# A change to a kernel

A Trainium2 kernel in Tile. Each change is traced through the code before it is run; then its result is given, and at the end why.

## The inputs

From the reference program:

~~~python
D_MODEL = 1024
BATCH = 1
SEQ = 1024
DEPTH = 2
CTX_LEN = 256
GRID_W = 64
Q_BLOCK = 128
ROPE_BASE = 10000.0
EPS = 1e-6
GQA_HEADS = 8
GQA_KV_HEADS = 2
GQA_HEAD_DIM = 64
MLA_HEADS = 8
MLA_Q_RANK = 256
MLA_KV_RANK = 128
MLA_NOPE_DIM = 64
MLA_ROPE_DIM = 32
MLA_V_DIM = 64
ATTN_WIDTH = GQA_HEADS * GQA_HEAD_DIM + MLA_HEADS * MLA_V_DIM
ATTN_SPLITS = (GQA_HEADS * GQA_HEAD_DIM, GQA_KV_HEADS * GQA_HEAD_DIM, GQA_KV_HEADS * GQA_HEAD_DIM,
               MLA_Q_RANK, MLA_KV_RANK, MLA_ROPE_DIM, ATTN_WIDTH)
ATTN_IN = (GQA_HEADS + 2 * GQA_KV_HEADS) * GQA_HEAD_DIM + MLA_Q_RANK + MLA_KV_RANK + MLA_ROPE_DIM + ATTN_WIDTH
HY_WIDTH = D_MODEL
HY_ORDER = 2
HY_SHORT = 3
HY_BANDS = 16
HY_EMB = 1 + 2 * HY_BANDS
HY_FFN = 64
HY_FAST_DECAY = 0.3
HY_SLOW_DECAY = 1.5
HY_DECAY_TARGET = 1e-2
kernel_name = "hybrid_gqa_mla_hyena_prefix_dit"
~~~

The reference program's inputs, by name, type and shape:

~~~text
x: float32 [1, 1024, 1024]
c: float32 [1, 1024]
ctx: float32 [1, 256, 1024]
c_ctx: float32 [1024]
ada_w: float32 [2, 1024, 3072]
ada_b: float32 [2, 3072]
norm_w: float32 [2, 1024]
attn_w_in: float32 [1, 1024, 2208]
attn_q_norm: float32 [1, 64]
attn_k_norm: float32 [1, 64]
mla_q_norm: float32 [1, 256]
mla_kv_norm: float32 [1, 128]
mla_w_uq: float32 [1, 256, 768]
mla_w_ukv: float32 [1, 128, 1024]
attn_w_out: float32 [1, 1024, 1024]
hy_w_in: float32 [1, 1024, 4096]
hy_conv_w: float32 [1, 3, 3072]
hy_conv_b: float32 [1, 3072]
hy_ffn_w1: float32 [1, 33, 64]
hy_ffn_b1: float32 [1, 64]
hy_ffn_w2: float32 [1, 64, 64]
hy_ffn_b2: float32 [1, 64]
hy_ffn_w3: float32 [1, 64, 4096]
hy_ffn_b3: float32 [1, 4096]
hy_freq: float32 [1, 64]
hy_skip: float32 [1, 2, 1024]
hy_w_out: float32 [1, 1024, 1024]
final_norm_w: float32 [1024]
~~~

## The kernel

This version passes the check below. Parts that the changes do not touch are left out, as marked.

~~~python
from collections import deque
from contextlib import ExitStack
import numpy as np
import concourse.bass as bass
import concourse.tile as tile
from concourse import mybir
F32 = mybir.dt.float32
F32R = mybir.dt.float32r
AF = mybir.ActivationFunctionType
ALU = mybir.AluOpType
AX = mybir.AxisListType
PSUM = bass.MemoryType.PSUM
DRAM = bass.MemoryType.DRAM
P = 128
D = 1024
T = 1024
NT = 8
NC = 2
NK = 8
KEYS = 1280
EPS = 1e-6
SC_A = 64.0 ** -0.5
SC_M = 96.0 ** -0.5
PI_IN = 3.1415925
C1 = 6.28125
C2 = 0.0019350051879882812
# ... lines 27 to 32 stand in the diff
    def __init__(self):
        self.now = 0.0
# ... lines 35 to 41 stand in the diff
            r = next(s[2])
        except StopIteration:
            self.live.remove(s)
            return
        if callable(r):
            s[4] = r
            s[3] = self.now
# ... lines 49 to 54 stand in the diff
                if s[4] is not None and s[4]():
                    s[4] = None
                    s[3] = max(s[3], self.now)
            ok = [s for s in self.live if s[4] is None]
            if not ok:
# ... lines 60 to 66 stand in the diff
    nc.tensor.matmul(ps, lh, rh, start=start, stop=False)
    nc.tensor.matmul(ps, lh, rl, start=False, stop=False)
    nc.tensor.matmul(ps, ll, rh, start=False, stop=stop)
def f(ap):
    return ap.bitcast(F32)
def backbone(tc, I, out, dbg=None):
    nc = tc.nc
    es = ExitStack()
    def pool(name, side="left", **k):
        return tc.tile_pool(name=name, bufs=1, side=side, reuse_waits="tile", **k)
    def dump(name, ap):
        if dbg is not None and name in dbg:
            nc.sync.dma_start(dbg[name], ap)
    psum = es.enter_context(tc.tile_pool(name="psum", bufs=1, space=PSUM))
    dram = es.enter_context(tc.tile_pool(name="dram", bufs=1, space=DRAM))
    cp = es.enter_context(pool("const"))
    cnt = [0]
    def nm(s):
        cnt[0] += 1
        return f"{s}_{cnt[0]}"
    def pw():
        return psum.tile([P, 1024], F32, tag="w", bufs=2, name=nm("pw"))
    banks = deque(["t0", "t1", "c", "v"])
    def bank(t):
        return psum.tile([P, 512], F32, tag=t, bufs=1, name=nm("pq"))
    def pq():
        t = banks.popleft()
        banks.append(t)
        return bank(t)
    def staged(cost, write, read, delay=EV):
        got = []
        def claim():
            if banks:
                got.append(banks.popleft())
            return bool(got)
# ... lines 102 to 108 stand in the diff
    Kd = dram.tile([2, NT, P, 2048], F32, tag="Kd", name="Kd")
    zd = dram.tile([NT, P, T], F32, tag="zd", name="zd")
    gbd = dram.tile([2, D], F32, tag="gbd", name="gbd")
    ident = cp.tile([P, P], F32, tag="ident", name="ident")
    ones = cp.tile([P, P], F32, tag="ones", name="ones")
    nc.vector.memset(ones, 1.0)
    eps = cp.tile([P, 1], F32, tag="eps", name="eps")
    nc.vector.memset(eps, EPS)
    def colvec(pl, src, n, name):
        t = pl.tile([P, n], F32, tag=name, name=name)
        nc.scalar.dma_start(t, src.rearrange("(k p) -> p k", p=P))
        return t
    def rstd_of(pl, ssq, n, d, name):
        s = pl.tile([P, n], F32, tag="rs_s", bufs=3, name=nm(name))
        nc.scalar.activation(s, ssq, AF.Sqrt, bias=eps, scale=1.0 / d)
        r = pl.tile([P, n], F32, tag="rs_r", bufs=4, name=nm(name))
        nc.vector.reciprocal(r, s)
        return r
    ada = {}
    done = set()
    S = Streams()
    def ada_layer(pl, layer, who, bufs):
        w = I["ada_w"][layer].rearrange("(p k) n -> p k n", k=NK)
        bT = pl.tile([P, 2, NK], F32, tag="adab", bufs=1, name=nm("adab"))
        for i in range(2):
            nc.sync.dma_start(bT[:, i], I["ada_b"][layer, i * D:(i + 1) * D].rearrange("(k p) -> p k", p=P))
        ps = psum.tile([P, 512], F32, tag="c", bufs=1, name=nm("pada"))
        wts = []
# ... lines 137 to 143 stand in the diff
        yield 0, 2.5
        for j in range(2 * NK):
            load()
            for i in range(2):
                r_ = 64 * (j % 2) + 32 * i
# ... lines 149 to 155 stand in the diff
        for j in range(4):
            nc.tensor.transpose(ps[:, j * P:(j + 1) * P], row[:, j * P:(j + 1) * P], ident)
        pv = ps.rearrange("p (j i r) -> p i j r", i=4, r=32)
        yield 0.43, 0.3
        for r, n_ in enumerate(who):
            sh = cp.tile([P, NK], F32, tag=f"sh{n_}{layer}", name=f"sh{n_}{layer}")
            nc.vector.tensor_tensor(sh.rearrange("p (i j) -> p i j", j=4), pv[:, 0:2, :, r],
                                    bT[:, 0].rearrange("p (i j) -> p i j", j=4), ALU.add)
            sc = cp.tile([P, NK], F32, tag=f"sc{n_}{layer}", name=f"sc{n_}{layer}")
            nc.vector.tensor_tensor(sc.rearrange("p (i j) -> p i j", j=4), pv[:, 2:4, :, r],
                                    bT[:, 1].rearrange("p (i j) -> p i j", j=4), ALU.add)
            nc.vector.scalar_tensor_tensor(sc, sc, 1.0, nwT[layer], ALU.add, ALU.mult)
            ada[n_, layer, "shift"], ada[n_, layer, "scale"] = sh, sc
        done.add(("ada", layer))
    def ada_gate(pl, layer, bufs):
        w = I["ada_w"][layer].rearrange("(p k) n -> p k n", k=NK)
        ps = psum.tile([P, 512], F32, tag="c", bufs=1, name=nm("pada"))
        wts = []
# ... lines 174 to 180 stand in the diff
        yield 0, 2.5
        for k in range(NK):
            load()
            for i in range(2):
# ... lines 185 to 191 stand in the diff
        for i in range(2):
            r_ = slice(32 * i, 32 * i + 1)
            nc.vector.tensor_tensor(gb[r_], ps[r_], gb[r_], ALU.add)
            nc.sync.dma_start(gbd[layer:layer + 1, 512 * i:512 * i + 512], gb[r_])
    def modulate_T(pl, xr, hi, lo, t0, A, S):
        n = len(xr)
        W = n * P
        for k in range(NK):
            ps = pq()
            for i, t in enumerate(xr):
                nc.tensor.transpose(ps[:, i * P:(i + 1) * P], t[:, k * P:(k + 1) * P], ident)
            hv = hi[:, k, t0:t0 + W]
            nc.scalar.activation(hv, ps[:, :W], AF.Identity, bias=S[:, k:k + 1], scale=A[:, k:k + 1])
            raw = pl.tile([P, W], F32, tag="mraw", bufs=2, name=nm("mraw"))
            nc.vector.tensor_scalar(raw, ps[:, :W], A[:, k:k + 1], S[:, k:k + 1], ALU.mult, ALU.add)
            nc.gpsimd.tensor_tensor(lo[:, k, t0:t0 + W], raw, f(hv), ALU.subtract)
    def sum_sq(pl, xt, bufs=3):
        ssq = pl.tile([P, 1], F32, tag="ssq", bufs=4, name=nm("ssq"))
        xr = pl.tile([P, D], F32, tag="xr", bufs=bufs, name=nm("xr"))
        nc.scalar.activation(xr, xt, AF.Square, accum_out=ssq)
        return xr, rstd_of(pl, ssq, 1, D, "rx")
    def normalise(pl, xt, bufs=3):
        xr, r = sum_sq(pl, xt, bufs)
        nc.gpsimd.tensor_scalar(xr, xt, r, 0.0, ALU.mult, ALU.add)
        return xr
    ph = ExitStack()
    hp = ph.enter_context(pool("h", "right"))
    h0h = hp.tile([P, NK, T], F32R, tag="h0h", name="h0h")
    h0l = hp.tile([P, NK, T], F32R, tag="h0l", name="h0l")
    phx = ExitStack()
    hxp = phx.enter_context(pool("hx", "right"))
    hxh = hxp.tile([P, NK, 256], F32R, tag="hxh", name="hxh")
    hxl = hxp.tile([P, NK, 256], F32R, tag="hxl", name="hxl")
    ENG = {mybir.EngineType.PE, mybir.EngineType.Activation, mybir.EngineType.DVE, mybir.EngineType.Pool}
# ... lines 226 to 232 stand in the diff
    Hl = fp.tile([P, 16, P], F32R, tag="Hl", name="Hl")
    ind = fp.tile([34, P], F32R, tag="ind", name="ind")
    FKc = fp.tile([P, P], F32, tag="FK", name="FKc")
    FBk = fp.tile([P, 16, P], F32, tag="FBk", name="FBk")
    tng = fp.tile([P, 16], F32, tag="tng", name="tng")
    CB = 256
    b4s = [fp.tile([34, CB], F32R, tag=f"b4{i}", name=f"b4{i}") for i in range(2)]
    coef = {}
    def coefs(p):
        if p >= NT:
            return
        c = slice(p * P, p * P + P)
        w3v = I["hy_ffn_w3"][0].rearrange("k (o d c) -> d k o c", o=2, d=2)
        w3r = fp.tile([P, CB], F32, tag="w3r", bufs=1, name=nm("w3r"))
        for h in range(2):
            nc.sync.dma_start(w3r[64 * h:64 * h + 64, :].rearrange("k (o c) -> k o c", o=2), w3v[h][:, :, c])
        b3r = fp.tile([2, CB], F32, tag="b3r", bufs=1, name=nm("b3r"))
        nc.sync.dma_start(b3r.rearrange("d (o c) -> d o c", o=2), I["hy_ffn_b3"][0].rearrange("(o d c) -> d o c", o=2, d=2)[:, :, c])
        dl = fp.tile([P, P], F32, tag="dlt", bufs=2, name=nm("dlt"))
        nc.sync.dma_start(dl, I["absd"][c].partition_broadcast(P))
        coef[p] = [w3r, b3r, dl]
    def split_coefs(p):
        w3r, b3r, dl = coef[p]
        w3h = fp.tile([P, CB], F32R, tag="w3h", bufs=2, name=nm("w3h"))
        w3l = fp.tile([P, CB], F32R, tag="w3l", bufs=2, name=nm("w3l"))
        nc.scalar.copy(w3h, w3r)
        nc.gpsimd.tensor_tensor(w3l, w3r, f(w3h), ALU.subtract)
        b4 = b4s[p % 2]
        if p < 2:
            nc.vector.memset(f(b4), 0.0)
# ... lines 263 to 269 stand in the diff
        nc.sync.dma_start(emb, I["emb"])
        w1 = mp.tile([33, 64], F32, tag="w1", name="w1")
        nc.sync.dma_start(w1, I["hy_ffn_w1"][0])
        w2 = mp.tile([P, 64], F32, tag="w2", name="w2")
        fr = mp.tile([P, 1], F32, tag="fr", name="fr")
        b1 = mp.tile([P, 1], F32, tag="b1", name="b1")
        b2 = mp.tile([P, 1], F32, tag="b2", name="b2")
        hs = (slice(0, 64), slice(64, 128))
        for t, n_ in ((b1, "hy_ffn_b1"), (fr, "hy_freq")):
            for h in hs:
# ... lines 280 to 282 left out
        for h in hs:
            nc.sync.dma_start(w2[h, :], I["hy_ffn_w2"][0])
            nc.sync.dma_start(b2[h, :], I["hy_ffn_b2"].rearrange("a p -> p a"))
        coefs(0)
        nc.sync.dma_start(tng, I["tneg"])
        indr = mp.tile([34, P], F32, tag="indr", name="indr")
        nc.sync.dma_start(indr, I["ind"])
        nc.sync.dma_start(FKc, I["FK"])
        nc.sync.dma_start(ident, I["ident"])
# ... lines 292 to 301 stand in the diff
            k = mp.tile([P, 512], F32, tag="sk", bufs=2, name=nm("sk"))
            nc.vector.tensor_scalar(k, a, 1.0 / (2 * np.pi), MAGIC, ALU.mult, ALU.add)
            nc.vector.tensor_scalar(k, k, MAGIC, 0.0, ALU.subtract, ALU.add)
            for c in (C1, C2, C3):
# ... lines 306 to 509 stand in the diff
        nc.sync.dma_start(dbg["Kd"], Kd)
    ck_es = ExitStack()
    ckp = ck_es.enter_context(pool("ck"))
    ckh = ckp.tile([P, KEYS], F32R, tag="ckh", name="ckh")
    ckl = ckp.tile([P, KEYS], F32R, tag="ckl", name="ckl")
    kpe = ckp.tile([P, KEYS], F32R, tag="kpe", name="kpe")
    gt_es = ExitStack()
    gtp = gt_es.enter_context(pool("gate"))
    gT = gtp.tile([P, NK, T], F32, tag="gT", name="gT")
    pp_es = ExitStack()
    pp = pp_es.enter_context(pool("pout"))
    NKT = NC + NT
    pA = pp.tile([P, NKT, 288], F32, tag="pA", name="pA")
    pB = pp.tile([P, NKT, 128], F32, tag="pB", name="pB")
    pC = pp.tile([P, NT, 256], F32, tag="pC", name="pC")
    pD = pp.tile([P, NT, 512], F32, tag="pD", name="pD")
# ... lines 526 to 531 left out
    def evac(dst, src):
        flip[0] ^= 1
        if flip[0]:
            nc.scalar.copy(dst, src)
        else:
            nc.vector.tensor_copy(dst, src)
    def banks4():
        flip[0] ^= 1
        if flip[0]:
            return [pq() for _ in range(4)]
        return [ps[:, c:c + 512] for ps in (pw(), pw()) for c in (0, 512)]
    wp_es = [None, None]
    halves = {}
    def load_half(ci, hf):
        w, cols, _ = chunks[ci]
        if hf == 0 and ci == 0:
            wp_es[0] = ExitStack()
            wp_es[1] = wp_es[0].enter_context(pool("wa"))
        wp = wp_es[1]
        W = 320
        wh = wp.tile([P, 4, W], F32R, tag="wh", bufs=3, name=nm("wh"))
        wl = wp.tile([P, 4, W], F32R, tag="wl", bufs=3, name=nm("wl"))
        for k in range(4):
# ... lines 555 to 557 left out
            nc.scalar.copy(wh[:, k, :w], r[:, :w])
            nc.gpsimd.tensor_tensor(wl[:, k, :w], r[:, :w], f(wh[:, k, :w]), ALU.subtract)
        halves[ci, hf] = (wh, wl)
    def in_chunks():
        load_half(0, 0)
        load_half(0, 1)
        for ci in range(4):
            w, _, outs = chunks[ci]
            tiles = ([("x", t) for t in range(NC)] if ci < 2 else []) + [("l", t) for t in range(NT)]
# ... lines 567 to 569 left out
            for gi, g in enumerate(groups):
                bk = banks4()
                for hf in range(2):
# ... lines 573 to 575 left out
                    for (who, t), ps in zip(g, bk):
                        hh, hl = (hxh, hxl) if who == "x" else (h0h, h0l)
                        for k in range(4):
                            c = slice(t * P, (t + 1) * P)
                            mm3(nc, ps[:, :w], hh[:, 4 * hf + k, c], hl[:, 4 * hf + k, c], wh[:, k, :w], wl[:, k, :w],
                                hf == 0 and k == 0, hf == 1 and k == 3)
                        if hf == 1:
                            for dst, c0, at, n in outs:
                                if dst is pC and who == "x":
                                    continue
                                tt = t + NC if dst in (pA, pB) and who == "l" else t
                                evac(dst[:, tt, c0:c0 + n], ps[:, at:at + n])
                        yield 12 * w / 2400, 0
            if ci == 1:
                phx.close()
            done.add(("chunk", ci))
        wp_es[0].close()
        yield from gates()
    def gates():
        with pool("wg") as wp:
            wt = {}
            def load(i):
                if i < 8:
                    r = wp.tile([P, NK, P], F32, tag="wr", bufs=2, name=nm("wr"))
                    nc.sync.dma_start(r, win[:, :, 1184 + i * P:1184 + (i + 1) * P])
                    wh = wp.tile([P, NK, P], F32R, tag="wh", bufs=2, name=nm("wh"))
                    wl = wp.tile([P, NK, P], F32R, tag="wl", bufs=2, name=nm("wl"))
                    nc.scalar.copy(wh, r)
                    nc.gpsimd.tensor_tensor(wl, r, f(wh), ALU.subtract)
                    wt[i] = wh, wl
            load(0)
            for i in range(8):
                load(i + 1)
                wh, wl = wt.pop(i)
                ps = pw()
                for hf in range(2):
                    c = slice(hf * 512, (hf + 1) * 512)
                    for k in range(NK):
                        mm3(nc, ps[:, c], wh[:, k], wl[:, k], h0h[:, k, c], h0l[:, k, c], k == 0, k == NK - 1)
# ... lines 615 to 618 left out
    rp_es = ExitStack()
    tabs = {}
    def rope(rp, dst, x, n, h, C_, S_, hq):
        w = 4 * hq
        t1 = rp.tile([P, 1280], F32, tag="rt1", bufs=1, name=nm("rt1"))[:, :n * h * w].rearrange("p (t h e) -> p t h e", h=h, e=w)
        t2 = rp.tile([P, 1024], F32, tag="rt2", bufs=1, name=nm("rt2"))[:, :n * h * w].rearrange("p (t h e) -> p t h e", h=h, e=w)
        for hf in range(2):
            b_ = 2 * hq * hf
            for a_ in range(2):
                o_ = slice(b_ + a_ * hq, b_ + (a_ + 1) * hq)
                i_ = slice(b_ + (1 - a_) * hq, b_ + (2 - a_) * hq)
                nc.gpsimd.tensor_tensor(t2[:, :, :, o_], x[:, :, :, i_], S_[:, :, o_].unsqueeze(2).to_broadcast([P, n, h, hq]), ALU.mult)
        nc.vector.tensor_tensor(t1, x, C_.unsqueeze(2).to_broadcast([P, n, h, w]), ALU.mult)
        nc.vector.tensor_tensor(dst, t1, t2, ALU.add)
    def sumsq(rp, ss, x, m, d):
        sq = rp.tile([P, 1280], F32, tag="rt1", bufs=1, name=nm("hsq"))[:, :m * d].rearrange("p (m e) -> p m e", e=d)
        nc.scalar.activation(sq.rearrange("p m e -> p (m e)") if len(x.shape) == 2 else sq, x, AF.Square)
        nc.vector.tensor_reduce(ss, sq, AX.X, ALU.add)
    def elementwise():
        yield lambda: ("chunk", 1) in done
        rp = rp_es.enter_context(pool("rope", "right"))
        cs = rp.tile([P, 2, NT, 64], F32, tag="cs", name="cs")
        nc.sync.dma_start(cs[:, 0], I["cosA"])
        nc.sync.dma_start(cs[:, 1], I["sinA"])
        csK = rp.tile([P, 2, NT, 32], F32, tag="csK", name="csK")
# ... lines 644 to 654 left out
        tbk = rp.tile([P, 2, NT, 64], F32, tag="tbk", name="tbk")
        for a_ in range(2):
            nc.gpsimd.tensor_tensor(tbk[:, a_], cs[:, a_], wvs["k"][:, a_:a_ + 1].to_broadcast([P, NT, 64]), ALU.mult)
# ... lines 658 to 719 left out
    def latents():
        yield lambda: "ckv" in done and ("chunk", 3) in done
        yield 0, 2.0
        for t0, t1 in KB3:
            c = slice(t0 * P, t1 * P)
            W = (t1 - t0) * P
# ... lines 726 to 733 left out
        for t0, t1 in KB3:
            c = slice(t0 * P, t1 * P)
            W = (t1 - t0) * P
# ... lines 737 to 745 left out
    with tc.manual_schedule(engines=ENG):
# ... lines 747 to 766 left out
    QA, QB = {}, {}
    def stacks():
# ... lines 769 to 771 left out
        for t0, t1 in KB3:
            c = slice(t0 * P, t1 * P)
            W = (t1 - t0) * P
# ... lines 775 to 801 left out
    with tc.manual_schedule(engines=ENG):
# ... lines 803 to 815 left out
    def attention():
# ... lines 817 to 820 left out
        def keys_of(kind, h):
# ... lines 822 to 824 left out
            ka, kb, kc = box["K", h]
            return ka, QA[h], lambda gi, cs: [(kb, QB[h][:, cs]), (ka, QA[h][:, cs]), (kc, QA[h][:, cs])]
        mxs = {}
        def max_piece(gi, p):
            kind, h, q = groups[gi]
            K, Q, _ = keys_of(kind, h)
# ... lines 831 to 857 left out
        accs, pvs = {}, {}
        def pv(gi, s, PT, j):
# ... lines 860 to 865 left out
        def add(gi, s, PT, prev):
            if s == 1:
                accs[gi] = ap_.tile([P, 2, 512], F32, tag="acc", bufs=1, name=nm("acc"))
                nc.gpsimd.tensor_tensor(accs[gi], prev, PT, ALU.add)
            elif s in (2, 3):
                nc.gpsimd.tensor_tensor(accs[gi], accs[gi], PT, ALU.add)
            elif s == 4:
                nc.vector.tensor_tensor(accs[gi], accs[gi], PT, ALU.add)
                a = accs[gi]
                accs[gi] = ap_.tile([P, 512], F32, tag="acs", bufs=1, name=nm("acs"))
                nc.vector.tensor_tensor(accs[gi], a[:, 0], a[:, 1], ALU.add)
        Rs = {}
        def sums(gi):
# ... lines 879 to 906 left out
        for gi, (kind, h, q) in enumerate(groups):
# ... lines 908 to 913 left out
            for s in range(5):
# ... lines 915 to 918 left out
                cost = 0
# ... lines 920 to 934 left out
                PT = ap_.tile([P, 2, 512], F32, tag="PT", bufs=5, name=nm("PT"))
# ... lines 936 to 973 left out
    def key_stack(h):
        ka, kb, kc = box["K", h]
        src = I["w_ukv"]
# ... lines 977 to 995 left out
    def mla_prep():
# ... lines 997 to 1024 left out
        def nope(pr):
# ... lines 1026 to 1029 left out
            for hf in range(2):
                ps = mm_uq(wh, wl, hf)
                c = slice(hf * 512, hf * 512 + 512)
                for i in range(2):
                    b_ = slice(64 * i, 64 * i + 64)
                    A, B = QA[2 * pr + i], QB[2 * pr + i]
# ... lines 1036 to 1062 left out
        def pe_out(j, hs):
            for hf in range(2):
                c = slice(hf * 512, hf * 512 + 512)
                ph_, pl2 = box["pe", j, hf]
                for h in hs:
                    s_ = slice(32 * h, 32 * h + 32)
                    A, B = QA[4 * j + h], QB[4 * j + h]
# ... lines 1070 to 1151 left out
    with tc.manual_schedule(engines=ENG):
# ... lines 1153 to 1162 left out
    with pool("outp") as op:
# ... lines 1164 to 1174 left out
        def tail(t, ps):
            xt = ckp.tile([P, KEYS], F32, tag="ckh", bufs=1, name=nm("xt"))[:, :D]
            x1 = ckp.tile([P, KEYS], F32, tag="ckl", bufs=1, name=nm("x1"))[:, :D]
            nc.sync.dma_start(xt, xsrc[t])
            nc.vector.tensor_tensor(x1, ps, gb0, ALU.mult)
            nc.gpsimd.tensor_tensor(x1, x1, xt, ALU.add)
            nc.sync.dma_start(x1d[t], x1)
            if t > 1:
                yield lambda: ("tr", t // 2 - 1) in done
            xrs[t] = normalise(op, x1, 2)
            if t % 2 == 0:
                return
            yield 0, 6.5
            xr = [xrs.pop(t - 1), xrs.pop(t)]
            t0 = (t - 1) * P
            A, Sh = ada["l", 1, "scale"], ada["l", 1, "shift"]
            for k in range(NK):
                ps = pq()
                for i in range(2):
                    nc.tensor.transpose(ps[:, i * P:(i + 1) * P], xr[i][:, k * P:(k + 1) * P], ident)
                hv = h1h[:, k, t0:t0 + 256]
                nc.scalar.activation(hv, ps[:, :256], AF.Identity, bias=Sh[:, k:k + 1], scale=A[:, k:k + 1])
                raw = op.tile([P, 256], F32, tag="mraw", bufs=2, name=nm("mraw"))
                nc.vector.tensor_scalar(raw, ps[:, :256], A[:, k:k + 1], Sh[:, k:k + 1], ALU.mult, ALU.add)
                nc.gpsimd.tensor_tensor(h1l[:, k, t0:t0 + 256], raw, f(hv), ALU.subtract)
                yield 0.22, 0
            done.add(("tr", t // 2))
# ... lines 1202 to 1215 left out
        with tc.manual_schedule(engines=ENG):
# ... lines 1217 to 1221 left out
    done = set()
# ... lines 1223 to 1249 left out
    S = Streams()
# ... lines 1251 to 1291 left out
        nc.scalar.activation(u, ps, AF.Identity, bias=cw[:, 3, ct:ct + 1], scale=cw[:, 1, ct:ct + 1])
# ... lines 1293 to 1310 left out
    def conv(z, o, b):
        yield take("aT")
        free["aT"] -= 1
        aT = yp.tile([P, 16, P], F32, tag="caT", bufs=1, name=nm("caT"))
# ... lines 1315 to 1324 left out
        aus, Ks, A1s = {}, {}, {}
        skp = yp.tile([P, P], F32, tag="skp", bufs=2, name=nm("skp"))
        nc.sync.dma_start(skp, I["hy_skip"][0, o, b * P:(b + 1) * P].partition_broadcast(P))
        def load(uc):
            us = slice(4 * uc, 4 * uc + 4)
            au = yp.tile([P, 4, P], F32, tag="cau", bufs=2, name=nm("cau"))
            for i in range(4):
                u = 4 * uc + i
                nc.sync.dma_start(au[:, i, :], aT[8 * u:8 * u + 8, :, :])
            K = yp.tile([P, 2, 4, P], F32, tag="K", bufs=2, name=nm("K"))
            for h in range(2):
                nc.sync.dma_start(K[64 * h:64 * h + 64], Kv[:, :, us, :])
            if uc == 0:
                nc.sync.dma_start(K[64:65, 0, 0, :], Kd[o, b, 64:65, 0:P])
                nc.gpsimd.memset(K[0:1, 1, 0, :], 0.0)
                nc.gpsimd.memset(K[64:65, 1, 0, :], 0.0)
            nc.gpsimd.tensor_tensor(K[:, 0], K[:, 0], skp.unsqueeze(1).to_broadcast([P, 4, P]), ALU.add)
            aus[uc], Ks[uc] = au, K
        def spectrum(uc):
            au, K = aus.pop(uc), Ks.pop(uc)
# ... lines 1345 to 1347 left out
            pv = ps.rearrange("p (u c) -> p u c", c=P)
# ... lines 1349 to 1358 left out
        for uc in range(5):
# ... lines 1360 to 1393 left out
        for q in range(2):
# ... lines 1395 to 1397 left out
            pv = ps.rearrange("p (g c) -> p g c", c=P)
# ... lines 1399 to 1424 left out
    with tc.manual_schedule(engines=ENG):
# ... lines 1426 to 1430 left out
    with pool("fin") as op:
# ... lines 1432 to 1439 left out
        gb1 = op.tile([P, D], F32, tag="gb", name="gb1")
        nc.sync.dma_start(gb1, gbd[1].partition_broadcast(P))
        fw = op.tile([P, D], F32, tag="fw", name="fw")
# ... lines 1443 to 1445 left out
        for t in range(NT):
# ... lines 1447 to 1452 left out
            xt = op.tile([P, D], F32, tag="xt", bufs=2, name=nm("xt"))
# ... lines 1454 to 1472 left out
def constants():
    W = lambda num, den: np.exp(-2j * np.pi * (np.asarray(num) % den) / den)
# ... lines 1475 to 1488 left out
    FK = np.zeros((P, P))
# ... lines 1490 to 1494 left out
    t1 = np.arange(64)
    B = np.zeros((16, 64, 2, 2, 64))
# ... lines 1497 to 1516 left out
    FBk = np.zeros((P, 16, P))
# ... lines 1518 to 1546 left out
    lo, hi = np.log(1e-2) / 1.5, np.log(1e-2) / 0.3
    absd = np.abs(np.linspace(lo, hi, 1024))
    ind = np.zeros((34, P))
# ... lines 1550 to 1564 left out
    r = dict(FA=FA, FK=FK, FB=FB, FBk=FBk, GB=GB, IA=IA, emb=emb2, tneg=tneg, absd=absd, ind=ind,
# ... lines 1566 to 1568 left out
             ident=np.eye(P))
# ... lines 1570 to 1596 left out
~~~

## The check

Each version is built for the chip and then run in the instruction-level simulator with its race detector on. The run must end, and the outputs must be finite and agree with the reference within bounds. A version can fail by a data race, a semaphore race, a deadlock, NaN or inf, wrong values, a read of memory that it has not written, or a refusal by the build. The simulator fills memory that was never written with NaN and refuses most reads of bytes that still belong to an earlier tile. Tile gives a tile its slot at its first write; tiles of one tag take their slots in the order in which the code first writes them, while other ready work may be reordered; a deadlock over slots is found when the kernel is built.

## Change 1, to the kernel above

~~~diff
--- before.py
+++ after.py
@@ -27,6 +27,7 @@
 C3 = 3.0198372195022047e-07
 MAGIC = 12582912.0
 EV = 0.1
+KB = 2
 class Ctx:
     pass
 class Streams:
@@ -35,7 +36,7 @@
         self.live = []
         self.n = 0
     def add(self, prio, gen, delay=0.0):
-        self.live.append([prio, self.n, gen, self.now + delay, None])
+        self.live.append([prio, self.n, gen, self.now + delay, None, False])
         self.n += 1
     def step(self, s):
         try:
@@ -49,6 +50,7 @@
         else:
             self.now += r[0]
             s[3] = self.now + r[1]
+            s[5] = len(r) > 2
     def run(self):
         while self.live:
             for s in sorted(self.live, key=lambda s: s[:2]):
@@ -60,7 +62,7 @@
                 raise RuntimeError("streams wait for each other")
             go = [s for s in ok if s[3] <= self.now]
             if go:
-                self.step(min(go, key=lambda s: s[:2]))
+                self.step(min(go, key=lambda s: (not s[5], s[0], s[1])))
             else:
                 self.now = min(s[3] for s in ok)
 def mm3(nc, ps, lh, ll, rh, rl, start, stop):
@@ -102,7 +104,7 @@
         yield claim
         ps = bank(got[0])
         write(ps)
-        yield cost, delay
+        yield cost, delay, True
         read(ps)
         banks.append(got[0])
     x1d = dram.tile([NT, P, D], F32, tag="x1d", name="x1d")
@@ -137,7 +139,7 @@
         def load():
             j = len(wts)
             if j < 2 * NK:
-                wts.append(pl.tile([P, D], F32, tag="xt", bufs=bufs, name=nm("adaw")))
+                wts.append(pl.tile([P, D], F32, tag="adaw", bufs=bufs, name=nm("adaw")))
                 nc.sync.dma_start(wts[j], w[:, j // 2, j % 2 * D:(j % 2 + 1) * D])
         for j in range(bufs - 1):
             load()
@@ -149,7 +151,7 @@
                 nc.tensor.matmul(ps[r_:r_ + 32, :], sT[:, j // 2, :], wts[j][:, 512 * i:512 * i + 512],
                                  start=j < 2, stop=j > 2 * NK - 3)
             yield 0.5, 0.9
-        row = pl.tile([P, D], F32, tag="xt", bufs=bufs, name=nm("adar"))[:, :512]
+        row = pl.tile([P, D], F32, tag="adaw", bufs=bufs, name=nm("adar"))[:, :512]
         nc.vector.tensor_copy(row, ps)
         yield 0, 0.8
         ps = psum.tile([P, 512], F32, tag="c", bufs=1, name=nm("pada"))
@@ -174,7 +176,7 @@
         def load():
             k = len(wts)
             if k < NK:
-                wts.append(pl.tile([P, D], F32, tag="xt", bufs=bufs, name=nm("adaw")))
+                wts.append(pl.tile([P, D], F32, tag="adaw", bufs=bufs, name=nm("adaw")))
                 nc.sync.dma_start(wts[k], w[:, k, 2 * D:3 * D])
         for k in range(bufs - 1):
             load()
@@ -185,7 +187,7 @@
                 nc.tensor.matmul(ps[32 * i:32 * i + 32, :], sT[:, k, :], wts[k][:, 512 * i:512 * i + 512],
                                  start=k == 0, stop=k == NK - 1)
             yield 0.5, 0.9
-        gb = pl.tile([P, D], F32, tag="xt", bufs=bufs, name=nm("adag"))[:, :512]
+        gb = pl.tile([P, D], F32, tag="adaw", bufs=bufs, name=nm("adag"))[:, :512]
         for i in range(2):
             nc.sync.dma_start(gb[32 * i:32 * i + 1], I["ada_b"][layer:layer + 1, (4 + i) * 512:(5 + i) * 512])
         yield 0, 2.2
@@ -226,7 +228,7 @@
     fp_es = ExitStack()
     fp = fp_es.enter_context(pool("filt", "right"))
     craw = fp.tile([P, 2, NK], F32, tag="craw", name="craw")
-    sT = cp.tile([P, NK, 32], F32, tag="sT", name="sT")
+    sT = fp.tile([P, NK, 32], F32, tag="sT", name="sT")
     nc.vector.memset(sT, 0.0)
     nwT = []
     Hh = fp.tile([P, 16, P], F32R, tag="Hh", name="Hh")
@@ -263,7 +265,67 @@
         nc.scalar.copy(b4[0:2], b3r)
         nc.vector.tensor_tensor(b4[32:34], b3r, f(b4[0:2]), ALU.subtract)
         coef[p] = w3h, w3l, b4, dl
-    def mlp():
+    pre_es = ExitStack()
+    pre = pre_es.enter_context(pool("pre"))
+    xsrcs = [src[t] for src, n in ((I["ctx"].rearrange("b (g m) d -> g m (b d)", m=P), NC),
+                                   (I["x"].rearrange("b (m g) d -> g m (b d)", g=NT), NT)) for t in range(n)]
+    rr = fp.tile([P, NC + NT], F32, tag="rr", name="rr")
+    def modulations():
+        yield from ada_layer(pre, 0, ("l", "x"), 3)
+        yield from ada_layer(pre, 1, ("l",), 3)
+        for i in range(2):
+            yield from ada_gate(pre, i, 3)
+    def row_stats():
+        xs = []
+        def load():
+            if len(xs) < NC + NT:
+                xt = pre.tile([P, D], F32, tag="xt", bufs=2, name=nm("xs"))
+                nc.sync.dma_start(xt, xsrcs[len(xs)])
+                xs.append(xt)
+        load()
+        yield
+        for t in range(NC + NT):
+            load()
+            nc.scalar.activation(xs[t], xs[t], AF.Square, accum_out=rr[:, t:t + 1])
+            yield
+        nc.scalar.activation(rr, rr, AF.Sqrt, bias=eps, scale=1.0 / D)
+        nc.vector.reciprocal(rr, rr)
+        yield
+    def xprep():
+        xts = []
+        def load():
+            if len(xts) < NC + NT:
+                xt = pre.tile([P, D], F32, tag="xt", bufs=2, name=nm("xt"))
+                nc.sync.dma_start(xt, xsrcs[len(xts)])
+                xts.append(xt)
+        load()
+        yield
+        for t in range(NC + NT):
+            who, t0, hi, lo = ("x", t * P, hxh, hxl) if t < NC else ("l", (t - NC) * P, h0h, h0l)
+            A, Sh = ada[who, 0, "scale"], ada[who, 0, "shift"]
+            xt = xts[t]
+            nc.vector.tensor_scalar(xt, xt, rr[:, t:t + 1], 0.0, ALU.mult, ALU.add)
+            load()
+            for k0 in (0, 4):
+                yield
+                ps = pq()
+                for i in range(4):
+                    nc.tensor.transpose(ps[:, i * P:(i + 1) * P], xt[:, (k0 + i) * P:(k0 + i + 1) * P], ident)
+                yield
+                raw = pre.tile([P, 4, P], F32, tag="mraw", bufs=2, name=nm("mraw"))
+                for i in range(4):
+                    k = k0 + i
+                    c = slice(i * P, (i + 1) * P)
+                    nc.scalar.activation(hi[:, k, t0:t0 + P], ps[:, c], AF.Identity, bias=Sh[:, k:k + 1], scale=A[:, k:k + 1])
+                    nc.vector.tensor_scalar(raw[:, i], ps[:, c], A[:, k:k + 1], Sh[:, k:k + 1], ALU.mult, ALU.add)
+                v = (slice(None), slice(k0, k0 + 4), slice(t0, t0 + P))
+                nc.gpsimd.tensor_tensor(lo[v], raw, f(hi)[v], ALU.subtract)
+    def pull(g, n=1):
+        for _ in range(n):
+            next(g, None)
+    mods, stats, toks = modulations(), row_stats(), xprep()
+    banks.remove("c")
+    with tc.manual_schedule(engines=ENG):
         mp_es = ExitStack()
         mp = mp_es.enter_context(pool("mlp", "right"))
         emb = mp.tile([33, 2, 1024], F32, tag="emb", name="emb")
@@ -292,10 +354,9 @@
         nwT.extend(colvec(cp, I["norm_w"][i], NK, f"nwT{i}") for i in range(2))
         for i in range(2):
             nc.scalar.activation(sT[:, :, i], craw[:, i, :], AF.Silu)
-        done.add("x0")
+        pull(mods)
         Hr = mp.tile([P, 16, P], F32, tag="Hr", name="Hr")
         nc.gpsimd.memset(Hr, 0.0)
-        yield 0, 2.5
         def sin_arg(ps, b_):
             a = mp.tile([P, 512], F32, tag="sa", bufs=2, name=nm("sa"))
             nc.vector.tensor_scalar(a, ps, b_, fr, ALU.add, ALU.mult)
@@ -306,204 +367,146 @@
                 nc.vector.scalar_tensor_tensor(a, k, -c, a, ALU.mult, ALU.add)
             nc.vector.tensor_scalar(a, a, PI_IN, -PI_IN, ALU.min, ALU.max)
             return a
-        h1s, as_ = {}, {}
+        args = {}
         for q in (1, 0):
             ps = pq()
             for h in range(2):
                 nc.tensor.matmul(ps[64 * h:64 * h + 64, :], w1, emb[:, h, q * 512:(q + 1) * 512], start=True, stop=True)
-            as_[q] = sin_arg(ps, b1)
-            yield 1.0, 0
+            args[q] = sin_arg(ps, b1)
+        pss = {}
         for q in (1, 0):
             h1 = mp.tile([P, 512], F32, tag="h1", bufs=2, name=nm("h1"))
-            nc.scalar.activation(h1, as_[q], AF.Sin)
-            h1s[q] = h1
+            nc.scalar.activation(h1, args[q], AF.Sin)
+            pss[q] = pq()
+            for h in hs:
+                nc.tensor.matmul(pss[q][h, :], w2[h, :], h1[h, :], start=True, stop=True)
         nc.scalar.copy(ind, indr)
         split_coefs(0)
-        done.add("mlp1")
-        yield 0, 4.0
-        for q in (1, 0):
-            ps = pq()
-            for h in hs:
-                nc.tensor.matmul(ps[h, :], w2[h, :], h1s[q][h, :], start=True, stop=True)
-            as_[q] = sin_arg(ps, b2)
-            yield 1.0, 2.0
-        nc.sync.dma_start(FBk, I["FBk"])
-        for q in (1, 0):
+        pull(mods, 8)
+        decs = {}
+        def hidden(q):
             c = slice(8 * q, 8 * q + 8)
             for h in hs:
-                nc.scalar.activation(Hr[h, c, h], as_[q][h, :].rearrange("p (g m) -> p g m", m=64), AF.Sin)
+                nc.scalar.activation(Hr[h, c, h], args[q][h, :].rearrange("p (g m) -> p g m", m=64), AF.Sin)
             nc.scalar.copy(Hh[:, c], Hr[:, c])
             nc.vector.tensor_tensor(Hl[:, c], Hr[:, c], f(Hh[:, c]), ALU.subtract)
-            yield 0, 1.0
+        args[1] = sin_arg(pss[1], b2)
+        hidden(1)
+        args[0] = sin_arg(pss[0], b2)
+        hidden(0)
         mp_es.close()
-        fw_box.append(fw_es.enter_context(pool("filtw", "right")))
-        yield 0, 1.0
-        done.add("mlp")
-    fw_es = ExitStack()
-    fw_box = []
-    def gen(fw):
+        nc.sync.dma_start(FBk, I["FBk"])
+        fw_es = ExitStack()
+        fw = fw_es.enter_context(pool("filtw", "right"))
         steps = [(p, gq) for p in range(NT) for gq in range(3, -1, -1)]
-        decs = {}
-        def decay(i):
-            if i < len(steps):
-                p, gq = steps[i]
-                decs[i] = fw.tile([P, 4, P], F32, tag="dec", bufs=2, name=nm("dec"))
+        aTs, accs, sums, rns, kns, pws, aus = {}, {}, {}, {}, {}, {}, {}
+        def decay(n):
+            if n < len(steps):
+                p, gq = steps[n]
+                decs[n] = fw.tile([P, 4, P], F32, tag="dec", bufs=2, name=nm("dec"))
                 for j in range(4):
-                    nc.scalar.activation(decs[i][:, j], coef[p][-1], AF.Exp,
-                                         scale=tng[:, 4 * gq + j:4 * gq + j + 1])
+                    nc.scalar.activation(decs[n][:, j], coef[p][-1], AF.Exp, scale=tng[:, 4 * gq + j:4 * gq + j + 1])
+        def taps(n):
+            p, gq = steps[n]
+            w3h, w3l, b4, _ = coef[p]
+            pws[n] = pw()
+            for i in range(4):
+                g = 4 * gq + i
+                pv = pws[n][:, i * CB:(i + 1) * CB]
+                nc.tensor.matmul(pv, ind, b4, start=True, stop=False)
+                mm3(nc, pv, Hh[:, g], Hl[:, g], w3h, w3l, False, True)
+        def decayed(n):
+            kns[n] = fw.tile([P, 1024], F32, tag="kern", bufs=KB, name=nm("kern"))
+            v = "p (g o c) -> p g o c"
+            nc.vector.tensor_tensor(kns[n].rearrange(v, g=4, o=2), pws.pop(n).rearrange(v, g=4, o=2),
+                                    decs.pop(n).unsqueeze(2).to_broadcast([P, 4, 2, P]), ALU.mult)
+        def norms(n):
+            p, gq = steps[n]
+            if gq == 3:
+                accs[p] = fw.tile([P, 1024], F32, tag="kacc", bufs=1, name=nm("kacc"))
+                nc.scalar.activation(accs[p], kns[n], AF.Abs)
+                return
+            ab = fw.tile([P, 1024], F32, tag="kabs", bufs=1, name=nm("kabs"))
+            nc.scalar.activation(ab, kns[n], AF.Abs)
+            nc.gpsimd.tensor_tensor(accs[p], accs[p], ab, ALU.add)
+            if gq == 0:
+                acc = accs.pop(p)
+                nc.gpsimd.tensor_tensor(acc[:, :512], acc[:, :512], acc[:, 512:], ALU.add)
+                sums[p] = fw.tile([P, CB], F32, tag="ksum", bufs=1, name=nm("ksum"))
+                nc.gpsimd.tensor_tensor(sums[p], acc[:, :CB], acc[:, CB:2 * CB], ALU.add)
+        def first_stage(n, j):
+            p, gq = steps[n]
+            if p not in aTs:
+                aTs[p] = fw.tile([P, 16, CB], F32, tag="aT", bufs=2, name=nm("aT"))
+            ps = pq()
+            nc.tensor.matmul(ps, FKc, kns[n][:, j * 512:(j + 1) * 512], start=True, stop=True)
+            g = 4 * gq + 2 * j
+            nc.scalar.copy(aTs[p][:, g:g + 2, :], ps.rearrange("p (g c) -> p g c", c=CB))
+        def regroup(p, uc):
+            aus[p, uc] = fw.tile([P, 4, CB], F32, tag="au", bufs=2, name=nm("au"))
+            for i in range(4):
+                u = 4 * uc + i
+                nc.sync.dma_start(aus[p, uc][:, i, :], aTs[p][8 * u:8 * u + 8, :, :])
+        def second_stage(p, uc, j):
+            ps = pq()
+            for i in range(2):
+                nc.tensor.matmul(ps[:, i * CB:(i + 1) * CB], FBk[:, 4 * uc + 2 * j + i, :], aus[p, uc][:, 2 * j + i, :],
+                                 start=True, stop=True)
+            return ps
+        def spectra(p, uc, j, ps):
+            kc = fw.tile([P, 2, 2, P], F32, tag="kc", bufs=2, name=nm("kc"))
+            nc.vector.tensor_tensor(kc.rearrange("p h u c -> p u h c"), ps.rearrange("p (u h c) -> p u h c", h=2, c=P),
+                                    rns[p].rearrange("p (h c) -> p h c", c=P).unsqueeze(1).to_broadcast([P, 2, 2, P]), ALU.mult)
+            u0 = 4 * uc + 2 * j
+            nc.sync.dma_start(Kd[:, p, :, u0 * P:(u0 + 2) * P].rearrange("h p f -> p h f"), kc.rearrange("p h u c -> p h (u c)"))
         coefs(1)
         decay(0)
-        for n, (p, gq) in enumerate(steps):
-            if gq == 3:
-                w3h, w3l, b4, dl = coef[p]
-                if p > 1:
-                    yield lambda: ("B", p - 2) in done
-                aT = fw.tile([P, 16, CB], F32, tag="aT", bufs=2, name=nm("aT"))
-                acc = fw.tile([P, 1024], F32, tag="kacc", bufs=1, name=nm("kacc"))
-            ps = pw()
-            for i in range(4):
-                g = 4 * gq + i
-                pv = ps[:, i * CB:(i + 1) * CB]
-                nc.tensor.matmul(pv, ind, b4, start=True, stop=False)
-                mm3(nc, pv, Hh[:, g], Hl[:, g], w3h, w3l, False, True)
-            yield 1.71, 2.0
-            kn = fw.tile([P, 1024], F32, tag="kern", bufs=3, name=nm("kern"))
-            nc.vector.tensor_tensor(kn.rearrange("p (g o c) -> p g o c", g=4, o=2), ps.rearrange("p (g o c) -> p g o c", g=4, o=2),
-                                    decs.pop(n).unsqueeze(2).to_broadcast([P, 4, 2, P]), ALU.mult)
+        N = len(steps)
+        for n in range(N + 6):
+            p, q = n // 4, n % 4
+            pb, ub = divmod(n - 6, 4)
+            if n < N:
+                taps(n)
             decay(n + 1)
-            if gq == 3:
-                nc.scalar.activation(acc, kn, AF.Abs)
-            else:
-                ab = fw.tile([P, 1024], F32, tag="kabs", bufs=1, name=nm("kabs"))
-                nc.scalar.activation(ab, kn, AF.Abs)
-                nc.gpsimd.tensor_tensor(acc, acc, ab, ALU.add)
-            if gq == 0:
-                nc.gpsimd.tensor_tensor(acc[:, :512], acc[:, :512], acc[:, 512:], ALU.add)
-                sums = fw.tile([P, CB], F32, tag="ksum", bufs=1, name=nm("ksum"))
-                nc.gpsimd.tensor_tensor(sums, acc[:, :CB], acc[:, CB:2 * CB], ALU.add)
-                S.add(6, tail(fw, p, aT, sums, kn), 2.0)
-                coefs(p + 2)
-                coef.pop(p)
-            else:
-                S.add(2, first_stage(aT, kn, 4 * gq), 6.0)
-            if gq == 2 and p + 1 < NT:
-                split_coefs(p + 1)
-    def first_stage(aT, kn, g0):
-        for j in range(2):
-            yield from staged(
-                0.86, lambda ps: nc.tensor.matmul(ps, FKc, kn[:, j * 512:(j + 1) * 512], start=True, stop=True),
-                lambda ps: nc.scalar.copy(aT[:, g0 + 2 * j:g0 + 2 * j + 2, :], ps.rearrange("p (g c) -> p g c", c=CB)))
-    def tail(fw, p, aT, sums, kn):
-        yield from first_stage(aT, kn, 0)
-        aus = {}
-        def load(uc):
-            au = fw.tile([P, 4, CB], F32, tag="au", bufs=2, name=nm("au"))
-            for i in range(4):
-                u = 4 * uc + i
-                nc.sync.dma_start(au[:, i, :], aT[8 * u:8 * u + 8, :, :])
-            aus[uc] = au
-        yield lambda: p == 0 or ("B", p - 1) in done
-        load(0)
-        load(1)
-        yield 0, 4.0
-        rn = fw.tile([P, CB], F32, tag="rn", bufs=2, name=nm("rn"))
-        yield from staged(0.43, lambda ps: nc.tensor.matmul(ps[:, :CB], ones, sums, start=True, stop=True),
-                          lambda ps: nc.vector.reciprocal(rn, ps[:, :CB]))
-        for uc in range(4):
-            au = aus.pop(uc)
-            for j in range(2):
-                def second(ps):
-                    for i in range(2):
-                        nc.tensor.matmul(ps[:, i * CB:(i + 1) * CB], FBk[:, 4 * uc + 2 * j + i, :], au[:, 2 * j + i, :],
-                                         start=True, stop=True)
-                def out(ps):
-                    kc = fw.tile([P, 2, 2, P], F32, tag="kc", bufs=2, name=nm("kc"))
-                    nc.vector.tensor_tensor(kc.rearrange("p h u c -> p u h c"), ps.rearrange("p (u h c) -> p u h c", h=2, c=P),
-                                            rn.rearrange("p (h c) -> p h c", c=P).unsqueeze(1).to_broadcast([P, 2, 2, P]), ALU.mult)
-                    u0 = 4 * uc + 2 * j
-                    nc.sync.dma_start(Kd[:, p, :, u0 * P:(u0 + 2) * P].rearrange("h p f -> p h f"),
-                                      kc.rearrange("p h u c -> p h (u c)"))
-                yield from staged(0.85, second, out)
-            if uc < 2:
-                load(uc + 2)
-        done.add(("B", p))
-    xsrcs = (("x", I["ctx"].rearrange("b (g m) d -> g m (b d)", m=P), NC),
-             ("l", I["x"].rearrange("b (m g) d -> g m (b d)", g=NT), NT))
-    def row_stats(ap):
-        ssq = fp.tile([P, NC + NT], F32, tag="ssq", name="ssq")
-        srcs = [src[t] for _, src, nt in xsrcs for t in range(nt)]
-        xs = []
-        def load():
-            xt = ap.tile([P, D], F32, tag="xt", bufs=4, name=nm("xs"))
-            nc.sync.dma_start(xt, srcs[len(xs)])
-            xs.append(xt)
-        for t in range(3):
-            load()
-        yield 0, 2.5
-        for t in range(NC + NT):
-            if len(xs) < NC + NT:
-                load()
-            nc.scalar.activation(xs[t], xs[t], AF.Square, accum_out=ssq[:, t:t + 1])
-            yield 0, 1.5
-        rr = fp.tile([P, NC + NT], F32, tag="rr", name="rr")
-        nc.scalar.activation(rr, ssq, AF.Sqrt, bias=eps, scale=1.0 / D)
-        nc.vector.reciprocal(rr, rr)
-        rst.extend(rr[:, t:t + 1] for t in range(NC + NT))
-    rst = []
-    def xprep(xp):
-        srcs = [src[t] for _, src, nt in xsrcs for t in range(nt)]
-        xts = []
-        def load():
-            if len(xts) < NC + NT:
-                xt = xp.tile([P, D], F32, tag="xt", bufs=4, name=nm("xt"))
-                nc.sync.dma_start(xt, srcs[len(xts)])
-                xts.append(xt)
-        load()
-        load()
-        yield 0, 3.0
-        for (who, _, nt), hi, lo in zip(xsrcs, (hxh, h0h), (hxl, h0l)):
-            A, Sh = ada[who, 0, "scale"], ada[who, 0, "shift"]
-            for t in range(0, nt, 2):
-                t_ = t + (NC if who == "l" else 0)
-                xs = xts[t_:t_ + 2]
-                load()
-                load()
-                for i, xt in enumerate(xs):
-                    nc.vector.tensor_scalar(xt, xt, rst[t_ + i], 0.0, ALU.mult, ALU.add)
-                    yield 0, 1.0
-                t0 = t * P
-                for k in range(NK):
-                    hv = hi[:, k, t0:t0 + 256]
-                    raw = xp.tile([P, 256], F32, tag="mraw", bufs=2, name=nm("mraw"))
-                    def write(ps):
-                        for i in range(2):
-                            nc.tensor.transpose(ps[:, i * P:(i + 1) * P], xs[i][:, k * P:(k + 1) * P], ident)
-                    def read(ps):
-                        nc.scalar.activation(hv, ps[:, :256], AF.Identity, bias=Sh[:, k:k + 1], scale=A[:, k:k + 1])
-                        nc.vector.tensor_scalar(raw, ps[:, :256], A[:, k:k + 1], Sh[:, k:k + 1], ALU.mult, ALU.add)
-                    yield from staged(0.22, write, read)
-                    yield 0, 0.5
-                    nc.gpsimd.tensor_tensor(lo[:, k, t0:t0 + 256], raw, f(hv), ALU.subtract)
-    def tokens():
-        with pool("ada0") as ap:
-            yield lambda: "x0" in done
-            yield from ada_layer(ap, 0, ("l", "x"), 4)
-            yield from row_stats(ap)
-        with pool("xprep") as xp:
-            yield from xprep(xp)
-            yield from ada_layer(xp, 1, ("l",), 4)
-            for i in range(2):
-                yield from ada_gate(xp, i, 4)
-            banks.append("c")
-    def filters():
-        yield lambda: "mlp" in done
-        yield from gen(fw_box[0])
-    banks.remove("c")
-    S.add(-1, mlp(), 0)
-    S.add(5, filters(), 0)
-    S.add(7, tokens(), 0)
-    with tc.manual_schedule(engines=ENG):
-        S.run()
+            if n >= 6:
+                ps0 = second_stage(pb, ub, 0)
+            if n < N:
+                decayed(n)
+            if n >= 6:
+                spectra(pb, ub, 0, ps0)
+            if n < N:
+                norms(n)
+            if 0 < n <= N:
+                first_stage(n - 1, 0)
+                first_stage(n - 1, 1)
+            if n >= 6:
+                ps1 = second_stage(pb, ub, 1)
+            if n >= 5 and n - 5 < 4 * NT:
+                if (n - 5) % 4 == 0:
+                    pn = pq()
+                    r = (n - 5) // 4
+                    nc.tensor.matmul(pn[:, :CB], ones, sums.pop(r), start=True, stop=True)
+                    rns[r] = fw.tile([P, CB], F32, tag="rn", bufs=2, name=nm("rn"))
+                    nc.vector.reciprocal(rns[r], pn[:, :CB])
+                regroup(*divmod(n - 5, 4))
+            if n >= 6:
+                spectra(pb, ub, 1, ps1)
+            if n < N:
+                if q == 1 and p + 1 < NT:
+                    split_coefs(p + 1)
+                if q == 2 and p + 2 < NT:
+                    coefs(p + 2)
+            pull(mods, 3 if n >= N or n < 3 else 1)
+            if n < 12:
+                pull(stats)
+            if n == 12:
+                pull(toks, 2)
+            if 12 < n < 33:
+                pull(toks, 2)
+        for g in (mods, stats, toks):
+            assert next(g, g) is g
+    banks.append("c")
+    pre_es.close()
     fw_es.close()
     fp_es.close()
     if dbg is not None and "Kd" in dbg:
~~~

### Trace

1. Hunks in order.
- `KB = 2` is new.
- `Streams` entries gain a sixth field. `step` sets `s[5] = len(r) > 2`, and `run` sorts on it.
- `staged` yields a third value.
- The `ada_layer` and `ada_gate` weights move from tag `xt` to tag `adaw`.
- `sT` moves from `cp` to `fp`.
- New pool `pre` (left) holds `adab`, `adaw` 3 deep, `xt` 2 and `mraw` 2. `rr` is in `fp`.
- `row_stats`, `xprep` and `modulations` become generators advanced by `pull`.
- `mlp` is inlined. `gen`, `first_stage` and `tail` become one loop over `n in range(N + 6)`. `kern` goes from 3 buffers to `KB`.

2. Do the two kernel-tap buffers suffice? `decayed(n)` writes slot n%2, the slot of n-2. The readers of `kns[n-2]` are `norms(n-2)`, issued in trip n-2, and `first_stage(n-2, 0/1)`, issued in trip n-1. At n=2 slot 0 held tile 0, and both matmuls on it were written in trip 1. At n=31 slot 1 held tile 29, read in trip 30. Every reader precedes the write, so Tile's release can be met.

3. `aT`, 2 buffers. `aTs[p]` is first written by `first_stage(4p, 0)` in trip 4p+1. The last reader of `aTs[p-2]` is `regroup(p-2, 3)` in trip 4(p-2)+3+5 = 4p. For p=2 that is write in 9, last read in 8; for p=7, 29 and 28. `regroup(p, 0)` in trip 4p+5 needs all 16 groups, and `first_stage(4p+3, ·)` ran in trip 4p+4. Group indices 12,14,8,10,4,6,0,2 with width 2 cover 0..15.

4. `au`: `regroup` in trip n takes the slot of trip n-2, whose matmuls ran in trip n-1. In trip 6 `second_stage(0,0,·)` reads what trip 5 wrote. The last regroup is n=36, divmod(31,4) = (7,3), and the last second stage is n=37. So `Kd` gets all 8×4×2 blocks, and `u0` runs 0..14.

5. Norms. `accs[p]` is made in trip 4p and popped in 4p+3; `sums[p]` is written in 4p+3 and read in 4p+5; the next `ksum` comes in 4p+7. `rns[r]` is written in 4r+5 and used in trips 4r+6..4r+9. In trip 4r+9 `rns[r+1]` takes the other slot before `spectra(r,3,1)`, and `rns[r]` stays intact with `bufs=2`.

6. Coefficients. `coefs(1)` overwrites the `w3r` that `split_coefs(0)` has read. `split_coefs(1)` runs in n=1 and `coefs(2)` in n=2. `dlt` has 2 slots, so `coefs(p+2)` reuses that of p; the last reader is `decay(4p+3)`, issued in trip 4p+2 before it. `taps(4)` finds the four-element tuple. `decay(4)` in n=3 reads `coef[1][-1]`, which is `dl`. `b4s[(p+1)%2]` was last read by `taps(4p-1)`, before trip 4p+1. `dec`: `decay(n+1)` takes the slot of n-1, read by `decayed(n-1)`.

7. PSUM. `w` is 2 tiles of 2 banks, and t0, t1, c, v make 8. With `banks.remove("c")`, `pq` cycles over three. Does any trip hold a bank past its reuse? `ps0` is read before the next `pq()`. `ps1` and `pn` are two different banks, both read before the next `pq`. In the MLP `pss[1]` and `pss[0]` are two adjacent banks, with only `mods` on "c" between. Token `ps` needs the pull parity checked.

8. Token pulls. Pull 1 loads; pull 2 normalises tile 0. Pulls 3 and 4 transpose then read, and 5 and 6 do the second half and start tile 1. n=12 makes two, and n=13..32 make 40, so 42 in all. Tile 9 uses pulls 39..42, and the 42nd exhausts the generator. Each transpose/read pair falls inside one `pull(toks, 2)`, so no bank spans a trip. `xt`: the load after tile 1's normalise takes tile 0's slot, whose transposes were in pulls 3 and 5.

9. Statistics pulls: 1 + 10 + 1 = 12, in n=0..11. The assertion's `next` then ends the generator. `rr` columns 0..9 are all written by `accum_out` before the in-place Sqrt, and finished in n=11, one trip before `toks` reads them.

10. Modulation pulls. `ada_layer` yields 1+16+1+1 = 19, `ada_gate` 1+8+1 = 10 as printed; 58 in total, so pull 59 exhausts. Supplied: 1+8, then 9 for n<3, 29 for n=3..31, 18 for n=32..37, giving 65. Layer 0 is complete at pull 20. By n=12 the count is 9+9+10 = 28, before `ada[who, 0, "scale"]` is read. `sT`, `ident` and `nwT` are written before the first `pull(mods)`. `adaw` at 3: load j+2 takes slot (j-1)%3, already consumed. `sT` dies with `fp`, after the assertions.

11. Does "c" survive the interleaving? The accumulation in `pada` uses its own bank, one quadrant per (j%2, i), with start at j<2. `first_mm` elsewhere clears only its own bank, as the Trainium skill's PSUM page says. The second `pada` follows `tensor_copy(row, ps)`.

12. Space is near the limit, so it is added in bytes. h and hx: 65536+16384 = 81920. filt: craw 64, sT 1024, Hh/Hl 16384, ind 512, FK 512, FBk 8192, tng 64, b4 2048, w3r 1024, b3r 1024, dlt 1024, w3h/w3l 4096, rr 64 = 36032. filtw: dec 4096, kern 8192, kacc 4096, kabs 4096, ksum 1024, aT 32768, au 8192, rn 2048, kc 4096 = 68608. Right: 186560. Left: const 512+512+32+64+192 = 1312; pre 64+12288+8192+4096 = 24640; together 25952. Total 212512 against 208 KiB = 212992, the usable size the Trainium skill's SBUF page gives as approximate. A few hundred bytes remain. It fits on the printed tiles, though a further hidden constant could eat into that.

13. Operands. `lo[v]` and `f(hi)[v]` are [P,4,P] in SBUF on GpSimd, matching `raw`; PSUM is read only by ACT and DVE. In-place Square and `tensor_scalar` cover the same elements. `Hr` is memset before `hidden`, whose results feed `Hh` and `Hl` before `mp_es.close()`. MLP `sa` has 2 slots: the new `args[1]` replaces the old one, read by its Sin already.

14. Removed waits. `"x0"`, `"mlp"` and `("B", p)` served the removed streams; straight-line order replaces them. In `Streams`, two-value yields leave `s[5]` False, so order there is unchanged. Printed later code has no `staged` call; the left-out lines cannot be judged. `banks.append("c")` restores four banks, and the pools close in stack order.

15. Weighing: no slot, bank or pull count disagrees. The riskiest new access is `decayed(n)` over `kns[n-2]` with `KB = 2`, closed by `first_stage(n - 1, 1)` in the preceding trip. The remaining doubt is the few hundred bytes of space, which would be a build refusal. The forecast is a pass.

Verdict before the run: it passes the check (chance of passing: 80 in 100).

### Result

The version passed the check.

## Why change 1 passed

A near version deadlocked:

~~~text
DeadlockException: Deadlock detected!
Tile pq_230_1099 (needed by I-1100, InstMatmult from kernel.py::442) is waiting for a slot of tag 't1' of pool 'psum' (bufs=1); all of that tag's slots are held by pq_222_1058.
Tile au_250_1184 (needed by I-1185, InstDMACopy from kernel.py::449) is waiting for a slot of tag 'au' of pool 'filtw' (bufs=2); all of that tag's slots are held by au_216_1037, au_232_1105.
Tile adaw_252_1192 (needed by I-1193, InstDMACopy from kernel.py::143) is waiting for a slot of tag 'adaw' of pool 'pre' (bufs=3); all of that tag's slots are held by adaw_202_984, adaw_220_1051, adaw_237_1120.
[cut]
~~~

From that version to this one:

~~~diff
--- before.py
+++ after.py
@@ -501,5 +501,5 @@
                 pull(stats)
             if n == 12:
-                pull(toks)
+                pull(toks, 2)
             if 12 < n < 33:
                 pull(toks, 2)
~~~

The tight place is the token bank under a round robin of three: `banks.remove("c")` leaves t0, t1 and v. `xprep` takes its bank and transposes on odd pulls and reads it on even ones. `pull(toks, 2)` at `n == 12` spends pulls 1 and 2, so trips 13 to 32 each hold one whole write and read pair, and no token bank is live when the next trip calls `pq()`.

With `pull(toks)` there, trip 13 makes pulls 2 and 3 and ends just after the transposes. Counting `nm` names backwards and forwards fits: pq_222 is that bank. Trip 14 then creates the pw, dec, first `second_stage` bank, kern, kc and kabs tiles (223 to 228), pq_229 for `first_stage(n - 1, 0)` and pq_230 for `first_stage(n - 1, 1)`. That is the third `pq()` after pq_222, so it returns to t1. The reads that free pq_222 come in pull 4, at the end of trip 14, behind this matmul in written order. The au_250 and adaw_252 waits are likely downstream, since au_216 and older `adaw` tiles are read by PE work behind the stuck matmul. The deciding rule comes from the code's order together with the message's slot holder.

On a chip. No chip run of this version is shown, and a pass in the simulator leaves that open.

The trace in hindsight. Step 8 decided it: pulls 3 and 4 fall together, "so no bank spans a trip", and the recount holds: 2 + 40 = 42 pulls, the last ending tile 9. Step 7 rightly left the token bank open until then. Recounts also hold for 12 statistics pulls, 65 supplied against 59 needed modulation pulls, and 212512 bytes with a few hundred left. Step 15 gives `decayed(n)` as the riskiest access, yet the near version broke at the pull parity of step 8. The pass settles step 12's doubt about left-out constants for the build, and shows that the left-out lines step 14 could not judge do not break the check.

To carry over. When streams become generators pulled from one straight-line loop over a round robin of single-slot banks, check at every pull boundary whether a bank has been written but not read, and count the allocations before its read against the number of banks.
